# A change to a kernel

A Trainium2 kernel in Tile. Each change is traced through the code before it is run; then its result is given, and at the end why.

## The inputs

From the reference program:

~~~python
D_MODEL = 1024
BATCH = 1
SEQ = 2048
DEPTH = 2
GRID_W = 64
CTX_LEN = 256
EPS = 1e-6
N_DIR = 2
CONV_K = 3
SSD_HEADS = 6
SSD_HEAD_DIM = 64
SSD_GROUPS = 2
SSD_HPG = SSD_HEADS // SSD_GROUPS
SSD_STATE = 64
SSD_CHUNK = 128
SSD_WIDTH = SSD_HEADS * SSD_HEAD_DIM
GDN_HEADS = 4
GDN_HEAD_DIM = 64
GDN_CHUNK = 64
GDN_WIDTH = GDN_HEADS * GDN_HEAD_DIM
ATTN_Q_HEADS = 6
ATTN_KV_HEADS = 2
ATTN_GROUP = ATTN_Q_HEADS // ATTN_KV_HEADS
ATTN_HEAD_DIM = 64
ATTN_WIDTH = ATTN_Q_HEADS * ATTN_HEAD_DIM
ATTN_KV_WIDTH = ATTN_KV_HEADS * ATTN_HEAD_DIM
ATTN_BLOCK = 128
ROPE_THETA = 10000.0
D_MIX = SSD_WIDTH + GDN_WIDTH + ATTN_WIDTH
CONV_SPLITS = (SSD_WIDTH, SSD_GROUPS * SSD_STATE, SSD_GROUPS * SSD_STATE, GDN_WIDTH, GDN_WIDTH, GDN_WIDTH)
CONV_DIM = sum(CONV_SPLITS)
PROJ_SPLITS = (CONV_DIM, SSD_WIDTH, N_DIR * SSD_HEADS, GDN_WIDTH, N_DIR * GDN_HEADS, N_DIR * GDN_HEADS,
               ATTN_WIDTH, ATTN_KV_WIDTH, ATTN_KV_WIDTH, ATTN_WIDTH)
def setup_inputs(seed: int = 0) -> dict:
    key = jax.random.key(seed)
    ks = jax.random.split(key, 24)
    f32 = jnp.float32
    def nrm(k, shape, s):
        return jax.random.normal(k, shape, f32) * s
    def dt_bias_init(k, shape):
        dt = jnp.exp(jax.random.uniform(k, shape, f32, math.log(1e-3), math.log(1e-1)))
        return dt + jnp.log(-jnp.expm1(-dt))
    return {
        'x': nrm(ks[0], (BATCH, SEQ, D_MODEL), 1.0),
        'c': nrm(ks[1], (BATCH, D_MODEL), 1.0),
        'ctx': nrm(ks[2], (BATCH, CTX_LEN, D_MODEL), 1.0),
        'c_ctx': nrm(ks[3], (D_MODEL,), 1.0),
        'norm_w': 1.0 + nrm(ks[4], (DEPTH, D_MODEL), 0.02),
        'w_mod': nrm(ks[5], (DEPTH, D_MODEL, 3 * D_MODEL), D_MODEL ** -0.5),
        'b_mod': nrm(ks[6], (DEPTH, 3 * D_MODEL), 0.01),
        'w_in': nrm(ks[7], (DEPTH, D_MODEL, PROJ_DIM), D_MODEL ** -0.5),
        'conv_w': nrm(ks[8], (DEPTH, CONV_K, CONV_DIM), CONV_K ** -0.5),
        'conv_b': nrm(ks[9], (DEPTH, CONV_DIM), 0.01),
        'ssd_A_log': jnp.log(jax.random.uniform(ks[10], (DEPTH, N_DIR, SSD_HEADS), f32, 1.0, 16.0)),
        'ssd_dt_bias': dt_bias_init(ks[11], (DEPTH, N_DIR, SSD_HEADS)),
        'ssd_D': 1.0 + nrm(ks[12], (DEPTH, SSD_HEADS), 0.1),
        'ssd_norm_w': 1.0 + nrm(ks[13], (DEPTH, SSD_WIDTH), 0.02),
        'gdn_A_log': jnp.log(jax.random.uniform(ks[14], (DEPTH, N_DIR, GDN_HEADS), f32, 1.0, 16.0)),
        'gdn_dt_bias': dt_bias_init(ks[15], (DEPTH, N_DIR, GDN_HEADS)),
        'gdn_norm_w': 1.0 + nrm(ks[16], (DEPTH, GDN_HEAD_DIM), 0.02),
        'q_norm_w': 1.0 + nrm(ks[17], (DEPTH, ATTN_HEAD_DIM), 0.02),
        'k_norm_w': 1.0 + nrm(ks[18], (DEPTH, ATTN_HEAD_DIM), 0.02),
        'w_out': nrm(ks[19], (DEPTH, D_MIX, D_MODEL), D_MIX ** -0.5),
    }
def setup_inputs(seed=0):
    import zlib
    import numpy as np
    out = dict(_drawn_inputs(seed))
    spreads = {}
    factors = {'ctx': 3.143,
     'norm_w': 3.513,
     'b_mod': 3.564,
     'conv_b': 8.0,
     'ssd_D': 22.448,
     'ssd_norm_w': 14.906,
     'gdn_norm_w': 8.0,
     'q_norm_w': 8.0,
     'k_norm_w': 8.0}
    for name, (base, spread) in spreads.items():
        noise = np.random.default_rng([zlib.crc32(name.encode()), seed]).standard_normal(out[name].shape)
        drawn = base * np.exp(spread * noise) if base else spread * noise
        out[name] = jnp.asarray(drawn.astype(out[name].dtype))
    for name, factor in factors.items():
        out[name] = (out[name] * factor).astype(out[name].dtype)
    return out
~~~

## The kernel

This version passes the check below. Parts that the changes do not touch are left out, as marked.

~~~python
from contextlib import ExitStack
import numpy as np
import concourse.bass as bass
import concourse.tile as tile
from concourse import mybir
from concourse._compat import with_exitstack
F32 = mybir.dt.float32
F32R = mybir.dt.float32r
AF = mybir.ActivationFunctionType
ALU = mybir.AluOpType
AX = mybir.AxisListType
PSUM = bass.MemoryType.PSUM
DRAM = bass.MemoryType.DRAM
P = 128
D = 1024
KD = D // P
LC, LX = 256, 2048
NTOK = LC + LX
NT = NTOK // P
TC = LC // P
DEPTH = 2
# ... lines 22 to 28 left out
HS, HG, HQ, HK = 6, 4, 6, 2
GRP = [(0, 6), (6, 6), (12, 6)]
GT = 768
def rev(t):
    return TC - 1 - t if t < TC else NT + TC - 1 - t
def _consts():
    k = np.arange(P)
    kk, ii = k[:, None], k[None, :]
    same = (kk // 64) == (ii // 64)
    loc = np.arange(64)[None, :]
    kl = kk % 64
    parts = dict(
        ident=np.eye(P),
# ... lines 42 to 44 left out
        ones=np.ones((P, P)),
# ... lines 46 to 54 left out
    return off, np.concatenate(arrs, axis=1)
# ... lines 56 to 68 left out
def hybrid_kernel(ctx, tc, x, c, ctx_in, c_ctx, norm_w, w_mod, b_mod, w_in, conv_w, conv_b, ssd_A_log,
# ... lines 70 to 72 left out
    const = ctx.enter_context(tc.tile_pool(reuse_waits="tile", name="const", bufs=1))
    lay = ctx.enter_context(tc.tile_pool(reuse_waits="tile", name="lay", bufs=2))
    dram = ctx.enter_context(tc.tile_pool(name="dram", bufs=1, space=DRAM))
# ... lines 76 to 79 left out
    def cc(n):
        o, w = C_OFF[n]
        return cst[:, o:o + w]
    ident = cc("ident")
    identr = const.tile([P, P], F32R, name="identr")
# ... lines 85 to 90 left out
    with tc.tile_pool(reuse_waits="tile", name="ini", bufs=1) as ini:
# ... lines 92 to 102 left out
    qt_d = dram.tile([P, HQ, NTOK], F32, name="qt_d")
# ... lines 104 to 112 left out
    sm_d = dram.tile([HQ * NTOK], F32, name="sm_d")
    xn_d = dram.tile([NT, P, 384], F32, name="xn_d")
    mx_d = dram.tile([D, NTOK], F32, name="mx_d")
# ... lines 116 to 132 left out
    def layer_vectors(l, L, ps=None):
        lv = L[0]
        with ExitStack() as vx:
            vp = vx.enter_context(tc.tile_pool(reuse_waits="tile", name="vec", bufs=1))
            if ps is None:
                pool = vx.enter_context(tc.tile_pool(reuse_waits="tile", name="vps0", bufs=1, space=PSUM, side="right"))
                ps = lambda name: pool.tile([P, 512], F32, name=name)
# ... lines 140 to 147 left out
            pt = ps("ptv")
# ... lines 149 to 154 left out
        for o, n, src in ((0, 12, ssd_dt_bias[l].rearrange("a b -> (a b)")),
                          (12, 8, gdn_dt_bias[l].rearrange("a b -> (a b)")),
                          (20, 12, ssd_A_log[l].rearrange("a b -> (a b)")),
                          (32, 8, gdn_A_log[l].rearrange("a b -> (a b)")), (40, 6, ssd_D[l])):
            nc.sync.dma_start(rowv[:, o:o + n], src[None, :].to_broadcast([P, n]))
        for a, src in enumerate((q_norm_w, k_norm_w)):
            nc.sync.dma_start(qkw[:, a, :], src[l:l + 1, :].to_broadcast([P, 64]))
    def modulation(l, L, ps=None, parts=(0, 1), hook=None, wmp=None):
        lv, mod, rowv, qkw = L
        last = l == DEPTH - 1
        wm = w_mod[l].rearrange("(p k) n -> p k n", k=KD)
        early = ps is None
        with ExitStack() as vx:
            if ps is None:
                pool = vx.enter_context(tc.tile_pool(reuse_waits="tile", name="vps1", bufs=1, space=PSUM, side="right"))
                ps = lambda name: pool.tile([P, 512], F32, name=name, bufs=2 if name == "pmv" else 1)
            if early:
                wmp = vx.enter_context(tc.tile_pool(reuse_waits="tile", name="wm", bufs=6, side="right"))
            for nb in (0, 2, 1, 3, 4, 5):
# ... lines 174 to 176 left out
                pm = ps("pmv")[0:4, :]
                kn = 2
                for kh in range(KD // kn):
                    if hook and nb == 0 and kh == 3:
                        hook()
                    ks = slice(kn * kh, kn * kh + kn)
# ... lines 183 to 187 left out
                    eng = nc.gpsimd if kh % 2 == 1 else nc.vector
# ... lines 189 to 194 left out
                nc.vector.tensor_copy(mr, pm)
                two = cc("two")[0:4, :]
                if nb < 4:
                    pt = ps("pmt")[:, 0:8]
                    for j in range(4):
                        nc.tensor.matmul(pt[:, 2 * j:2 * j + 2], mr[:, j * P:(j + 1) * P], two, start=True, stop=True)
                    mt = mod[nb % 2][:, 4 * (nb // 2):4 * (nb // 2) + 4, :]
                    nc.vector.tensor_tensor(out=mt, in0=pt.rearrange("p (j c) -> p j c", c=2),
                                            in1=lv[:, 4 * nb:4 * nb + 4, None].to_broadcast([P, 4, 2]), op=ALU.add)
                    if nb >= 2:
                        nc.vector.scalar_tensor_tensor(out=mt, in0=mt, scalar=1.0,
                                                       in1=lv[:, 16 + 4 * nb:20 + 4 * nb, None].to_broadcast([P, 4, 2]), op0=ALU.add, op1=ALU.mult)
                else:
                    pt = ps("pmt")[0:2, :]
                    nc.tensor.matmul(pt, two, mr, start=True, stop=True)
                    bg = wmp.tile([2, 512], F32, name="bg", bufs=1)
                    nc.sync.dma_start(bg, b_mod[l:l + 1, ns].to_broadcast([2, 512]))
                    nc.vector.tensor_tensor(out=bg, in0=pt, in1=bg, op=ALU.add)
                    nc.sync.dma_start(gt_d[l, :, (nb - 4) * 512:(nb - 3) * 512], bg)
                yield
    for l in range(DEPTH):
        last = l == DEPTH - 1
        if l == 0:
            L = layer_tiles()
            def first():
                constants()
                layer_vectors(0, L)
            for _ in modulation(0, L, parts=(0,), hook=first):
                pass
            layer_rows(0, L)
        lv, mod, rowv, qkw = L
        kvx = ExitStack()
# ... lines 227 to 233 stand in the diff
            npool = ax.enter_context(tc.tile_pool(reuse_waits="tile", name="np", bufs=2))
            hp = ax.enter_context(tc.tile_pool(reuse_waits="tile", name="hp", bufs=1))
            wtp = ax.enter_context(tc.tile_pool(reuse_waits="tile", name="wtp", bufs=2))
            wp = ax.enter_context(tc.tile_pool(reuse_waits="tile", name="wp", bufs=2))
            cp = ax.enter_context(tc.tile_pool(reuse_waits="tile", name="cp", bufs=2))
            ptr = ax.enter_context(tc.tile_pool(reuse_waits="tile", name="ptr", bufs=3, space=PSUM))
            pmm = ax.enter_context(tc.tile_pool(reuse_waits="tile", name="pmm", bufs=5, space=PSUM))
            halo = hp.tile([P, NM, 2], F32, name="halo")
# ... lines 242 to 248 left out
            def qk_tile(t, ps, h0, nh):
                W = nh * 64
                sq = npool.tile([P, 5, 64], F32, name="qsq", tag="qsq", bufs=1)
                nc.scalar.activation(out=sq[:, :nh, :].rearrange("p h d -> p (h d)"), in_=ps[:, :W], func=AF.Square)
                ss = npool.tile([P, 2, 5], F32, name="qss")
                nc.vector.tensor_reduce(ss[:, 0, :nh], sq[:, :nh, :], axis=AX.X, op=ALU.add)
                nc.vector.tensor_scalar(out=ss[:, 0, :nh], in0=ss[:, 0, :nh], scalar1=1.0 / 64, scalar2=EPS,
                                        op0=ALU.mult, op1=ALU.add)
                rsqrt(ss[:, 1, :nh], ss[:, 0, :nh], nh)
                xq = npool.tile([P, 5, 64], F32, name="xq")
                nc.vector.tensor_tensor(out=xq[:, :nh, :], in0=ps[:, :W].rearrange("p (h d) -> p h d", d=64),
                                        in1=ss[:, 1, :nh, None].to_broadcast([P, nh, 64]), op=ALU.mult)
                nq = min(nh, HQ - h0)
                for a, (b, e) in enumerate(((0, nq), (nq, nh))):
                    if e > b:
                        nc.gpsimd.tensor_tensor(out=xq[:, b:e, :], in0=xq[:, b:e, :], in1=qkw[:, a:a + 1, :].to_broadcast([P, e - b, 64]), op=ALU.mult)
                if t >= TC:
                    rp = npool.tile([P, 2, 64], F32, name="rp")
                    nc.scalar.dma_start(rp, rope_in[(t - TC) * P:(t - TC + 1) * P, :].rearrange("p (a d) -> p a d", a=2))
# ... lines 268 to 284 left out
                    nc.vector.tensor_copy(hl[:, 3:5, 1, 0:1], cc("ones")[:, 0:2, None])
                qo = npool.tile([P, 5, P], F32R, name="qo", bufs=1)
                ts = slice(t * P, (t + 1) * P)
                for a, b in ((0, 3), (3, 5)):
                    pt = ptr.tile([P, 4, P], F32R, name="ptq", tag="pt")
# ... lines 290 to 301 left out
            def prep(t0, tb):
                j = 1 if t0 + tb < TC else 0
                xs = []
                for u in range(2):
# ... lines 306 to 311 left out
                    nc.vector.tensor_scalar(out=ss[:, 0:1], in0=ss[:, 0:1], scalar1=1.0 / D, scalar2=EPS,
                                            op0=ALU.mult, op1=ALU.add)
                    rsqrt(ss[:, 1:2], ss[:, 0:1], 1)
                    nc.vector.tensor_scalar(out=xt, in0=xt, scalar1=ss[:, 1:2], scalar2=None, op0=ALU.mult)
                    xs.append(xt)
                sl = slice(tb * P, tb * P + 256)
                for k2 in range(KD // 2):
                    pt = ptr.tile([P, 2, 256], F32, name="pt")
                    for kq in range(2):
                        k = 2 * k2 + kq
                        for u in range(2):
                            nc.tensor.transpose(pt[:, kq, u * P:(u + 1) * P], xs[u][:, k * P:(k + 1) * P], ident)
                    ht = xp.tile([P, 2, 256], F32, name="ht")
                    for kq in range(2):
                        k = 2 * k2 + kq
                        nc.scalar.activation(out=ht[:, kq, :], in_=pt[:, kq, :], func=AF.Identity,
                                             bias=mod[k // 4][:, k % 4, j:j + 1], scale=mod[k // 4][:, 4 + k % 4, j:j + 1])
                    ks = slice(2 * k2, 2 * k2 + 2)
                    nc.vector.tensor_copy(hi[:, ks, sl], ht)
                    nc.vector.tensor_tensor(out=lo[:, ks, sl], in0=ht, in1=hi[:, ks, sl].bitcast(F32), op=ALU.subtract)
            def load_w(c0, w):
                wh = wp.tile([P, KD, w], F32R, name="wh", tag="wh")
                wl = wp.tile([P, KD, w], F32R, name="wl", tag="wl")
                for kh in range(2):
                    ks = slice(4 * kh, 4 * kh + 4)
                    wt = wtp.tile([P, 4, w], F32, name="wt", tag="wt")
                    nc.sync.dma_start(wt, w_l[:, ks, c0:c0 + w])
                    nc.scalar.copy(out=wh[:, ks, :], in_=wt)
                    nc.vector.tensor_tensor(out=wl[:, ks, :], in0=wt, in1=wh[:, ks, :].bitcast(F32), op=ALU.subtract)
                return wh, wl
            with (tc.high_priority() if l else ExitStack()):
                prep(0, 0)
            w_first = load_w(*blocks[0][1:3])
            prep(0, 2)
# ... lines 346 to 353 stand in the diff
                            t = t0 + u
                            if bi == len(blocks) - 1 and g < 2 and u in (2, 4):
                                prep(GRP[g + 1][0], u - 2)
                            if last and t < TC and arg in (0, 2):
                                continue
                            ps = pmm.tile([P, w], F32, name="ps", tag="ps")
                            n = 0
                            for k in range(KD):
                                a = slice(u * P, (u + 1) * P)
                                for hh, ww in ((hi, wh), (hi, wl), (lo, wh)):
                                    nc.tensor.matmul(ps, hh[:, k, a], ww[:, k, :], start=(n == 0), stop=(n == 3 * KD - 1))
                                    n += 1
                            if arg < 2:
                                zw = 334 if arg == 0 else 50
                                zn = cp.tile([P, 334], F32, name="zn", tag="zn")
                                if arg == 0:
                                    nc.scalar.activation(out=zn, in_=ps, func=AF.Tanh, scale=0.5)
                                    nc.vector.scalar_tensor_tensor(out=zn, in0=zn, scalar=1.0, in1=ps, op0=ALU.add, op1=ALU.mult)
                                    nc.sync.dma_start(zn_d[t, :, 0:334], zn)
                                else:
                                    nc.vector.tensor_copy(gates[:, t, 0:6], ps[:, 50:56])
                                    nc.vector.tensor_copy(gates[:, rev(t), 6:12], ps[:, 56:62])
                                    nc.vector.tensor_copy(gates[:, t, 12:16], ps[:, 318:322])
                                    nc.vector.tensor_copy(gates[:, rev(t), 16:20], ps[:, 322:326])
                                    nc.vector.tensor_copy(gates[:, t, 20:28], ps[:, 326:334])
                                    if last and t < TC:
                                        continue
                                    for o0, s0, n0 in ((0, 0, 50), (50, 62, 256)):
                                        nc.scalar.activation(out=zn[:, o0:o0 + n0], in_=ps[:, s0:s0 + n0], func=AF.Tanh, scale=0.5)
                                        nc.vector.scalar_tensor_tensor(out=zn[:, o0:o0 + n0], in0=zn[:, o0:o0 + n0], scalar=1.0,
                                                                       in1=ps[:, s0:s0 + n0], op0=ALU.add, op1=ALU.mult)
                                    nc.sync.dma_start(zn_d[t, :, 334:640], zn[:, 0:306])
                            else:
# ... lines 387 to 394 stand in the diff
                    else:
                        for m in range(w // P):
                            ch = c0 // P + m
                            if kind == "t":
                                W = GT + 3
                                raw = cp.tile([P, W], F32, name="raw")
                                o = 2
                                if g == 0:
# ... lines 403 to 408 left out
                            for sb, (s0, sn) in enumerate(((0, 256), (256, 512)) if g == 0 else ((0, 384), (384, 384))):
                                if last and g == 0 and sb == 0 and (kind == "z" or ch in (4, 5, 6)):
# ... lines 411 to 413 left out
                                ps = pmm.tile([P, sn], F32, name="ps", tag="ps")
                                n = 0
                                for k in range(KD):
                                    for ww, hh in ((wh, hi), (wh, lo), (wl, hi)):
                                        nc.tensor.matmul(ps, ww[:, k, m * P:(m + 1) * P], hh[:, k, s0:s0 + sn],
                                                         start=(n == 0), stop=(n == 3 * KD - 1))
                                        n += 1
                                if kind == "z":
                                    z = cp.tile([P, 512], F32, name="z", tag="z", bufs=1)
                                    nc.scalar.activation(out=z[:, :sn], in_=ps, func=AF.Tanh, scale=0.5)
                                    nc.vector.scalar_tensor_tensor(out=z[:, :sn], in0=z[:, :sn], scalar=1.0, in1=ps,
                                                                   op0=ALU.add, op1=ALU.mult)
                                    nc.sync.dma_start(zt_d[(arg + m) * P:(arg + m + 1) * P,
                                                           t0 * P + s0:t0 * P + s0 + sn], z[:, :sn])
                                else:
                                    d0 = s0 + 2 if g else s0 + 1 + sb
                                    nc.scalar.copy(out=raw[:, d0:d0 + sn], in_=ps)
                            if kind == "t":
                                nc.gpsimd.tensor_copy(halo[:, ch, :], raw[:, 768:770])
                                n0 = GT if g < 2 else GT + 1
                                acc = cp.tile([P, GT + 1], F32, name="acc", tag="acc", bufs=1)
                                th = cp.tile([P, GT + 1], F32, name="th", bufs=1)
                                nc.vector.tensor_scalar(out=acc[:, :n0], in0=raw[:, 1:1 + n0], scalar1=lv[:, 43 + ch:44 + ch],
                                                        scalar2=lv[:, 65 + ch:66 + ch], op0=ALU.mult, op1=ALU.add)
                                nc.vector.scalar_tensor_tensor(out=acc[:, :n0], in0=raw[:, 0:n0], scalar=lv[:, 32 + ch:33 + ch],
                                                               in1=acc[:, :n0], op0=ALU.mult, op1=ALU.add)
                                nc.vector.scalar_tensor_tensor(out=acc[:, :n0], in0=raw[:, 2:2 + n0], scalar=lv[:, 54 + ch:55 + ch],
                                                               in1=acc[:, :n0], op0=ALU.mult, op1=ALU.add)
                                nc.scalar.activation(out=th[:, :n0], in_=acc[:, :n0], func=AF.Tanh)
                                nc.vector.scalar_tensor_tensor(out=th[:, :n0], in0=th[:, :n0], scalar=1.0, in1=acc[:, :n0],
                                                               op0=ALU.add, op1=ALU.mult)
                                r0 = slice(ch * P, (ch + 1) * P)
                                if g == 0:
                                    nc.sync.dma_start(cv_d[r0, 0:256], th[:, 0:256])
                                    nc.sync.dma_start(cv_d[r0, 256:767], th[:, 257:768])
                                else:
                                    b0 = t0 * P - 1
                                    nc.sync.dma_start(cv_d[r0, b0:b0 + n0], th[:, :n0])
# ... lines 452 to 459 stand in the diff
            def banks(nx, n):
                psx.close()
                psg[:] = [nx and psx.enter_context(tc.tile_pool(reuse_waits="tile", name="ps_x", bufs=nx, space=PSUM)),
                          psx.enter_context(tc.tile_pool(reuse_waits="tile", name="ps_g", bufs=n, space=PSUM)), 0]
# ... lines 464 to 538 stand in the diff
            def load_wo():
                wsp = bx.enter_context(tc.tile_pool(reuse_waits="tile", name="wsp", bufs=5, side="right"))
                dpool.append(wsp)
                dw = bx.enter_context(tc.tile_pool(reuse_waits="tile", name="dw", bufs=1, side="right"))
                wo = w_out[l].rearrange("(k p) n -> p k n", p=P)
                raw = []
                for k in range(KD):
                    ws = wsp.tile([P, D], F32, name="ws", tag="ws")
                    nc.sync.dma_start(ws, wo[:, k, :])
                    raw.append(ws)
                    if k >= 5 - 1:
                        split_wo(dw, raw.pop(0))
                    yield
                while raw:
                    split_wo(dw, raw.pop(0))
            def split_wo(dw, ws):
                k = len(woh)
                woh.append(dw.tile([P, D], F32R, name=f"woh{k}"))
                wol.append(dw.tile([P, D], F32R, name=f"wol{k}"))
                nc.scalar.copy(out=woh[k], in_=ws)
                nc.vector.tensor_tensor(out=wol[k], in0=ws, in1=woh[k].bitcast(F32), op=ALU.subtract)
            def sslot(name):
                return ps_s.tile([P, 512], F32, name=name, tag="s")
            def next_layer():
                if not last:
                    Ln.append(layer_tiles())
                    layer_vectors(l + 1, Ln[0], ps=sslot)
                    yield
# ... lines 567 to 577 stand in the diff
                    fl = slice(HQ * q0, HQ * (q0 + qn))
                    nc.sync.dma_start(sm[:, :w], sm_d[fl].rearrange("(p w) -> p w", w=w))
                    nc.vector.reciprocal(sm[:, :w], sm[:, :w])
                    nc.sync.dma_start(sr_d[fl].rearrange("(p w) -> p w", w=w), sm[:, :w])
                def adv(gs, n):
                    while n and gs:
                        if next(gs[0], gs) is gs:
                            gs.pop(0)
                        else:
                            n -= 1
                side_work = load_wo()
                with tc.high_priority():
# ... lines 590 to 616 stand in the diff
                for _ in side_work:
                    pass
            gpx = bx.enter_context(ExitStack())
            gp = gpx.enter_context(tc.tile_pool(reuse_waits="tile", name="gp", bufs=1))
            gqx = ExitStack()
            gq = gqx.enter_context(tc.tile_pool(reuse_waits="tile", name="gq", bufs=1))
            ot0 = TC if last else 0
            sp = gq.tile([P, NT, 20], F32, name="sp")
# ... lines 625 to 627 left out
            be = gq.tile([P, NT, 8], F32, name="be")
# ... lines 629 to 633 left out
            def gating():
                with tc.tile_pool(reuse_waits="tile", name="gw", bufs=1) as gw:
                    xg = gw.tile([P, NT, 20], F32, name="xg")
                    nc.vector.tensor_tensor(out=xg, in0=gates[:, :, 0:20], in1=rowv[:, None, 0:20].to_broadcast([P, NT, 20]), op=ALU.add)
                    e = gw.tile([P, NT, 20], F32, name="e")
                    nc.scalar.activation(out=e, in_=xg, func=AF.Abs)
                    nc.scalar.activation(out=e, in_=e, func=AF.Exp, scale=-1.0)
                    u = gw.tile([P, NT, 20], F32, name="u")
                    nc.vector.tensor_scalar(out=u, in0=e, scalar1=2.0, scalar2=None, op0=ALU.add)
# ... lines 643 to 664 left out
                    def sums(mask, o, n):
                        pa = slot("pa")
                        nc.tensor.matmul(pa[:, 0:NT * n], mask, al[:, :, o:o + n], start=True, stop=True)
                        return pa[:, 0:NT * n].rearrange("p (t h) -> p t h", h=n)
# ... lines 669 to 691 left out
                    for ch in range(2):
                        pv = sums(cc("par")[:, ch:ch + 1].to_broadcast([P, P]), 12, 8)
# ... lines 694 to 696 left out
                    for d, (m, m2, o) in enumerate((("lef", "suf", 0), ("geb", "sub", 6))):
                        nc.scalar.activation(out=ecum[:, :, o:o + 6], in_=sums(cc(m), o, 6), func=AF.Exp)
                        nc.scalar.activation(out=dtd[:, :, o:o + 6], in_=sums(cc(m2), o, 6), func=AF.Exp)
                        pv = sums(cc("ones"), o, 6)
# ... lines 701 to 704 left out
            def ssd_states(S):
                with tc.tile_pool(reuse_waits="tile", name="sw1", bufs=2) as sw:
                    nc.gpsimd.memset(S[:, 0, :, :], 0.0)
                    for t in range(NT):
                        xb = sw.tile([P, 4, P], F32, name="xb")
                        nc.sync.dma_start(xb, cv_d[0:512, t * P:(t + 1) * P].rearrange("(m p) n -> p m n", p=P))
                        pt = slot("pt")
# ... lines 712 to 722 left out
                        pst = slot("pst")
# ... lines 724 to 737 left out
            def ssd_out(S):
                with tc.tile_pool(reuse_waits="tile", name="sw2", bufs=2) as sw:
# ... lines 740 to 799 left out
                    def back(t, yf):
                        pt = slot("pt")
# ... lines 802 to 817 left out
            def gdn_pre(rq, tiles, gw):
                def front(t):
# ... lines 820 to 828 left out
                    pt = slot("ptg")
# ... lines 830 to 857 left out
                def back(t, kq, kv_, pre, ee):
                    tsl = slice(t * P, (t + 1) * P)
                    wo_ = t >= ot0
                    pv = slot("ptv")
# ... lines 862 to 895 left out
            def gdn_solve(t0, ntl):
                np_ = ntl * 16
                with tc.tile_pool(reuse_waits="tile", name="gs", bufs=1, side="right") as gs:
                    N = gs.tile([P, 32, 32], F32, name="N")
                    B = gs.tile([P, 2, 32], F32, name="B")
                    X = gs.tile([P, 2, 32, 32], F32, name="X")
# ... lines 902 to 926 left out
            def gdn_chain(rq):
# ... lines 928 to 935 left out
                with ExitStack() as gx:
                    gr = gx.enter_context(tc.tile_pool(reuse_waits="tile", name="gr2", bufs=1))
                    gw = gx.enter_context(tc.tile_pool(reuse_waits="tile", name="gw2", bufs=2))
# ... lines 939 to 944 left out
                    def prep(u):
# ... lines 946 to 978 left out
                        pv = slot("pv")
# ... lines 980 to 1049 left out
                    pend = None
                    nxt = prep(0)
                    for u in range(NT):
# ... lines 1053 to 1056 left out
                        pend = (u, ox) if ox is not None else None
                    gdn_out(*pend, rq, gw)
            def gdn_out(u, oxs, rq, gw):
# ... lines 1060 to 1064 left out
                for d, t in enumerate(tl):
                    nc.sync.dma_start(zz[:, d], zn_d[t, :, 384:640].rearrange("p (h d) -> p h d", d=64))
                    nc.gpsimd.tensor_tensor(out=ox[d], in0=op_[:, d].rearrange("p (h n) -> p h n", n=64), in1=ox[d], op=ALU.add)
# ... lines 1068 to 1070 left out
                    nc.vector.tensor_reduce(ss[:, 0, d, :], sq, axis=AX.X, op=ALU.add)
# ... lines 1072 to 1076 left out
                nc.vector.tensor_scalar(out=s0, in0=s0, scalar1=1.0 / 64, scalar2=EPS, op0=ALU.mult, op1=ALU.add)
                rsqrt(s1, s0, 8)
                nc.vector.tensor_tensor(out=s1, in0=s1, in1=rf, op=ALU.mult)
                pt = slot("pto")
                for d in range(2):
                    nc.gpsimd.tensor_tensor(out=zz[:, d], in0=zz[:, d], in1=ss[:, 1, d, :, None].to_broadcast([P, 4, 64]), op=ALU.mult)
                    nc.vector.tensor_tensor(out=ox[d], in0=ox[d], in1=zz[:, d], op=ALU.mult)
                    for m in range(2):
                        nc.tensor.transpose(pt[:, (2 * d + m) * P:(2 * d + m + 1) * P], ox[d][:, 2 * m:2 * m + 2, :].rearrange("p h n -> p (h n)"), ident)
                mt = gw.tile([P, 4, P], F32, name="mto")
                nc.scalar.activation(out=mt.rearrange("p m n -> p (m n)"), in_=pt, func=AF.Copy, scale=lv[:, 79:80])
                for d, t in enumerate(tl):
                    nc.sync.dma_start(mx_d[384:640, t * P:(t + 1) * P].rearrange("(m p) n -> p m n", p=P), mt[:, 2 * d:2 * d + 2])
            gating()
            rq = gp.tile([P, NT, 4], F32, name="rq")
            with tc.tile_pool(reuse_waits="tile", name="gw1", bufs=2, side="right") as gw:
                for t0, ntl in ((0, 2), (2, 8), (10, 8)):
                    gdn_pre(rq, range(t0, t0 + ntl), gw)
                    gdn_solve(t0, ntl)
            with tc.tile_pool(reuse_waits="tile", name="sr", bufs=1) as sr:
                S = sr.tile([P, NT, 2, 192], F32, name="S")
                ssd_states(S)
# ... lines 1099 to 1107 stand in the diff
            gpx.close()
            splx.close()
            if not last:
                kvx.close()
                wmp = bx.enter_context(tc.tile_pool(reuse_waits="tile", name="wm", bufs=4))
            dp0 = bx.enter_context(tc.tile_pool(reuse_waits="tile", name="dp0", bufs=2, side="right"))
            dp = bx.enter_context(tc.tile_pool(reuse_waits="tile", name="dp", bufs=2))
            def load_mix(t):
                ts = slice(t * P, (t + 1) * P)
                parts = []
                for c, (k0, k1) in enumerate(((0, 5), (5, 8))):
                    pl_ = (dp0, dp)[c]
                    mt = pl_.tile([P, k1 - k0, P], F32, name=f"mt{c}", bufs=1)
                    nc.sync.dma_start(mt, mx_d[k0 * P:k1 * P, ts].rearrange("(k p) n -> p k n", p=P))
                    if c == 1:
# ... lines 1123 to 1125 left out
                        q0, qn = (0, LC) if t < TC else (LC + (t - TC) // 4 * 512, 512)
                        sv = sr_d[HQ * q0:HQ * (q0 + qn)].rearrange("(m a n) -> a m n", a=2, n=qn)[:, :, t * P - q0:(t + 1) * P - q0]
# ... lines 1128 to 1132 left out
                    nc.scalar.copy(out=mh, in_=mt)
                    ml = pl_.tile([P, k1 - k0, P], F32R, name=f"ml{c}")
                    nc.vector.tensor_tensor(out=ml, in0=mt, in1=mh.bitcast(F32), op=ALU.subtract)
                    parts += [(mh[:, k], ml[:, k]) for k in range(k1 - k0)]
                return parts
            def project(ps, mix, n):
                for k, (mh, ml) in enumerate(mix):
                    for i, (a, w) in enumerate(((mh, woh), (mh, wol), (ml, woh))):
# ... lines 1141 to 1157 left out
            pend, ahead = [], next_layer()
# ... lines 1159 to 1186 left out
def kernel(**inputs):
# ... lines 1188 to 1195 left out
    for name, a in given:
        arrays[f"in_{name}_dram"] = a
        args.append(nc.dram_tensor(f"in_{name}_dram", a.shape, _mybir.dt.from_np(a.dtype), kind="ExternalInput").ap())
    for i, (shape, dtype) in enumerate(_OUTS):
        dt = _mybir.dt.from_np(np.dtype(dtype))
        args.append(nc.dram_tensor(f"out_{i}_dram", shape, dt, kind="ExternalOutput").ap())
# ... lines 1202 to 1206 left out
~~~

## The check

Each version is built for the chip and then run in the instruction-level simulator with its race detector on. The run must end, and the outputs must be finite and agree with the reference within bounds. A version can fail by a data race, a semaphore race, a deadlock, NaN or inf, wrong values, a read of memory that it has not written, or a refusal by the build. The simulator fills memory that was never written with NaN and refuses most reads of bytes that still belong to an earlier tile. Tile gives a tile its slot at its first write; tiles of one tag take their slots in the order in which the code first writes them, while other ready work may be reordered; a deadlock over slots is found when the kernel is built. The race detector takes semaphore waits and drains, with what follows from them, as order. Queue order serves between TensorE's matmuls and transposes, except in the row-tile case below; on another engine it does not order a compute instruction's write after an earlier compute instruction's read, whatever the distance. It also counts as data races, when nothing orders them, two engines on one PSUM bank and 32-partition quadrant, reads included; two matmuls from different row tiles of one tiling mode into one bank and quadrant; and two Pool instructions in which different Q7 cores both read or both write the same 16 partitions, the cores being counted from each operand's start partition. A wait on an engine's compute instruction covers its earlier compute instructions. Most reads of SBUF or PSUM bytes last written under another tensor's name are refused, padding included.

## Change 1, to the kernel above

~~~diff
--- before.py
+++ after.py
@@ -227,7 +227,7 @@
         kv = kvx.enter_context(tc.tile_pool(reuse_waits="tile", name="kv", bufs=1, side="right" if l % 2 else "left"))
         khh = kv.tile([P, HK, NTOK], F32R, name="khh")
         klo = kv.tile([65, HK, NTOK], F32R, name="klo")
-        v1 = kv.tile([P, NT, 129], F32, name="v1")
+        v1 = kv.tile([P, NT, P], F32, name="v1")
         gates = lay.tile([P, NT, 28], F32, name="gates", bufs=1)
         with ExitStack() as ax:
             xp = ax.enter_context(tc.tile_pool(reuse_waits="tile", name="xp", bufs=2))
@@ -346,8 +346,6 @@
             prep(0, 4)
             for g, (t0, ntl) in enumerate(GRP):
                 for bi, (kind, c0, w, arg) in enumerate(blocks):
-                    if g == 0 and bi == 3:
-                        nc.gpsimd.tensor_copy(v1[:, :, 64:65], cc("ones")[:, None, 0:1].to_broadcast([P, NT, 1]))
                     wh, wl = load_w(c0, w) if g or bi else w_first
                     if kind == "n":
                         for u in range(ntl):
@@ -387,8 +385,7 @@
                                 if arg == 2:
                                     qk_tile(t, ps, 0, 5)
                                 else:
-                                    nc.vector.tensor_copy(v1[:, t, 0:64], ps[:, 192:256])
-                                    nc.vector.tensor_copy(v1[:, t, 65:129], ps[:, 256:320])
+                                    nc.vector.tensor_copy(v1[:, t, :], ps[:, 192:320])
                                     qk_tile(t, ps, 5, 3)
                         if bi == len(blocks) - 1 and g < 2:
                             prep(GRP[g + 1][0], 4)
@@ -452,8 +449,7 @@
         with ExitStack() as bx:
             splx = bx.enter_context(ExitStack())
             ap_ = splx.enter_context(tc.tile_pool(reuse_waits="tile", name="ap", bufs=2))
-            spl = splx.enter_context(tc.tile_pool(reuse_waits="tile", name="spl", bufs=2))
-            vh = []
+            apz = splx.enter_context(tc.tile_pool(reuse_waits="tile", name="apz", bufs=1))
             ps_s = bx.enter_context(tc.tile_pool(reuse_waits="tile", name="ps_s", bufs=3, space=PSUM))
             ps_o = bx.enter_context(tc.tile_pool(reuse_waits="tile", name="ps_o", bufs=1, space=PSUM))
             psx, psg = bx.enter_context(ExitStack()), []
@@ -464,75 +460,98 @@
             def slot(name):
                 return psg[1].tile([P, 512], F32, name=name, tag="g")
             def aslot(name):
-                psg[2] += 1
-                if psg[0] and psg[2] > 60 and psg[2] % 4 == 0:
-                    return psg[0].tile([P, 512], F32, name=name, tag="x")
                 return ps_s.tile([P, 512], F32, name=name, tag="s")
-            banks(1, 3)
-            def unit_max(h, q0, qn, k0t, k1t, st):
-                kvh = h // 3
-                q2 = ap_.tile([P, 512], F32R, name="q2", bufs=3)
+            banks(0, 3)
+            nmz = apz.tile([P, 2, 4, 65], F32R, name="nmz")
+            nc.gpsimd.memset(nmz.bitcast(F32), 0.0)
+            def unit_max(pr, q0, qn, k0t, k1t, st):
+                h0, nu = 2 * pr, qn // P
+                q2 = ap_.tile([P, 2, 512], F32R, name="q2", bufs=3)
+                qm = ap_.tile([65, 2, 512], F32R, name="qm", bufs=3)
                 with tc.high_priority():
-                    nc.sync.dma_start(q2[:, :qn].bitcast(F32), qt_d[:, h, q0:q0 + qn])
-                qm = ap_.tile([65, 512], F32R, name="qm", bufs=3)
-                nc.gpsimd.tensor_copy(qm[0:64, :qn], q2[0:64, :qn].bitcast(F32))
+                    nc.sync.dma_start(q2[:, :, :qn].bitcast(F32), qt_d[:, h0:h0 + 2, q0:q0 + qn])
+                    nc.sync.dma_start(qm[0:64, :, :qn].bitcast(F32), qt_d[0:64, h0:h0 + 2, q0:q0 + qn])
                 st.update(q2=q2, qm=qm)
                 kn = (k1t - k0t) * P
                 pieces = [(a, min(512, kn - a)) for a in range(0, kn, 512)]
-                nm = ap_.tile([P, 4], F32, name="nm")
-                for u in range(qn // P):
-                    mx = ap_.tile([P, 8], F32, name="mx", bufs=4)
-                    for i, (a, n) in enumerate(pieces):
-                        pq = aslot("pq")
-                        nc.tensor.matmul(pq[:, :n], q2[:, u * P:(u + 1) * P], khh[:, kvh, k0t * P + a:k0t * P + a + n],
-                                         start=True, stop=True)
-                        nc.vector.tensor_reduce(mx[:, i:i + 1], pq[:, :n], axis=AX.X, op=ALU.max)
-                        yield
-                    nc.vector.tensor_reduce(nm[:, u:u + 1], mx[:, 0:len(pieces)], axis=AX.X, op=ALU.max)
-                nc.vector.tensor_scalar(out=nm[:, :qn // P], in0=nm[:, :qn // P], scalar1=-1.0, scalar2=None, op0=ALU.mult)
+                mx = ap_.tile([P, 2, 4, 5], F32, name="mx")
+                for j in range(2):
+                    kvh = (h0 + j) // 3
+                    for u in range(nu):
+                        for i, (a, n) in enumerate(pieces):
+                            pq = aslot("pq")
+                            nc.tensor.matmul(pq[:, :n], q2[:, j, u * P:(u + 1) * P], khh[:, kvh, k0t * P + a:k0t * P + a + n],
+                                             start=True, stop=True)
+                            nc.vector.tensor_reduce(mx[:, j, u, i:i + 1], pq[:, :n], axis=AX.X, op=ALU.max)
+                            yield
+                for j in range(2):
+                    nc.vector.tensor_reduce(nmz[:, j, 0:nu, 64:65], mx[:, j, 0:nu, 0:len(pieces)], axis=AX.X, op=ALU.max, negate=True)
                 for _ in range(3):
                     yield
-                pm = aslot("pm")
-                for u in range(qn // P):
-                    nc.tensor.matmul(pm[64:65, u * P:(u + 1) * P], nm[:, u:u + 1], ident, start=True, stop=True)
-                nc.vector.tensor_copy(qm[64:65, :qn], pm[64:65, :qn])
+                for j in range(2):
+                    pm = aslot("pm")
+                    for u in range(nu):
+                        nc.tensor.matmul(pm[0:65, u * P:(u + 1) * P], nmz[:, j, u, :], identr, start=True, stop=True)
+                    nc.scalar.copy(out=qm[64:65, j, :qn], in_=pm[64:65, :qn])
                 yield
-            def unit_main(h, q0, qn, k0t, k1t, st, sp=()):
-                kvh = h // 3
+            def unit_main(pr, q0, qn, k0t, k1t, st, how):
+                h0 = 2 * pr
+                kvh = (h0 // 3, (h0 + 1) // 3)
                 q2, qm = st["q2"], st["qm"]
                 po = ps_o.tile([P, 512], F32, name="po", tag="po")
-                pend = []
+                pl = ps_o.tile([P, 512], F32, name="pl", tag="pl")
+                ones = cc("ones")[:, 0:64]
+                half = (slice(0, 64), slice(64, 128))
+                pend, held, acc = [], {}, {}
+                plan = [how(kt - k0t) for kt in range(k0t, k1t)]
+                n_pl = plan.count("P") + len({e for e in plan if e != "P"})
+                done = [0]
+                def sums(src):
+                    for j in range(2):
+                        nc.tensor.matmul(pl[half[j], :qn], ones, src[:, j, :qn], start=(done[0] == 0), stop=(done[0] == n_pl - 1))
+                    done[0] += 1
                 def pv():
-                    kt, pe, ph, pl = pend.pop(0)
-                    vs = slice(kvh * 64, kvh * 64 + 65)
-                    ops = [(v1, pe)] if ph is None else [(vh[0], ph), (vh[1], ph), (vh[0], pl)]
-                    for j, (v, p) in enumerate(ops):
-                        nc.tensor.matmul(po[0:65, :qn], v[:, kt, vs], p[:, :qn], start=(kt == k0t and j == 0),
-                                         stop=(kt == k1t - 1 and j == len(ops) - 1))
+                    kt, pe = pend.pop(0)
+                    for j in range(2):
+                        nc.tensor.matmul(po[half[j], :qn], v1[:, kt, kvh[j] * 64:kvh[j] * 64 + 64], pe[:, j, :qn],
+                                         start=(kt == k0t), stop=(kt == k1t - 1))
+                    if plan[kt - k0t] == "P":
+                        sums(pe)
                 for kt in range(k0t, k1t):
                     ks = slice(kt * P, (kt + 1) * P)
-                    pt = aslot("pst")
-                    nc.tensor.matmul(pt[:, :qn], khh[:, kvh, ks], q2[:, :qn], start=True, stop=False)
-                    nc.tensor.matmul(pt[:, :qn], klo[:, kvh, ks], qm[:, :qn], start=False, stop=True)
-                    pe = ap_.tile([P, 512], F32, name="pe", bufs=4)
-                    nc.scalar.activation(out=pe[:, :qn], in_=pt[:, :qn], func=AF.Exp, scale=0.125)
-                    ph = pl = None
-                    if kt in sp:
-                        ph = spl.tile([P, 512], F32R, name="ph", bufs=2)
-                        pl = spl.tile([P, 512], F32R, name="pl", bufs=2)
-                        nc.scalar.copy(out=ph, in_=pe)
-                        nc.vector.tensor_tensor(out=pl, in0=pe, in1=ph.bitcast(F32), op=ALU.subtract)
-                    pend.append((kt, pe, ph, pl))
-                    if len(pend) > (3 if sp else 1):
+                    pe = ap_.tile([P, 2, 512], F32, name="pe", bufs=5)
+                    for j in range(2):
+                        pt = aslot("pst")
+                        nc.tensor.matmul(pt[:, :qn], khh[:, kvh[j], ks], q2[:, j, :qn], start=True, stop=False)
+                        nc.tensor.matmul(pt[:, :qn], klo[:, kvh[j], ks], qm[:, j, :qn], start=False, stop=True)
+                        nc.scalar.activation(out=pe[:, j, :qn], in_=pt[:, :qn], func=AF.Exp, scale=0.125)
+                    e = plan[kt - k0t]
+                    if e != "P":
+                        eng = nc.gpsimd if e == "G" else nc.vector
+                        if e in acc:
+                            eng.tensor_tensor(out=acc[e][:, :, :qn], in0=acc[e][:, :, :qn], in1=pe[:, :, :qn], op=ALU.add)
+                        elif e in held:
+                            acc[e] = ap_.tile([P, 2, 512], F32, name="acc" + e, bufs=1)
+                            eng.tensor_tensor(out=acc[e][:, :, :qn], in0=held[e][:, :, :qn], in1=pe[:, :, :qn], op=ALU.add)
+                        else:
+                            held[e] = pe
+                    pend.append((kt, pe))
+                    if len(pend) >= 4:
+                        pv()
                         pv()
                     yield
                 while pend:
                     pv()
-                os_ = ap_.tile([65, 512], F32, name="os_", bufs=1)
-                nc.scalar.copy(out=os_[:, :qn], in_=po[0:65, :qn])
-                ob, sb_ = (0, 64) if kvh == 0 else (1, 0)
-                nc.sync.dma_start(sm_d[None, HQ * q0 + h * qn:HQ * q0 + (h + 1) * qn], os_[sb_:sb_ + 1, :qn])
-                nc.sync.dma_start(mx_d[640 + h * 64:704 + h * 64, q0:q0 + qn], os_[ob:ob + 64, :qn])
+                for e in held:
+                    sums(acc.get(e, held[e]))
+                os_ = ap_.tile([P, 512], F32, name="os_", bufs=1)
+                nc.scalar.copy(out=os_[:, :qn], in_=po[:, :qn])
+                sm_ = ap_.tile([65, 512], F32, name="sm_", bufs=1)
+                nc.scalar.copy(out=sm_[:, :qn], in_=pl[0:65, :qn])
+                for j in range(2):
+                    f0 = HQ * q0 + (h0 + j) * qn
+                    nc.sync.dma_start(sm_d[None, f0:f0 + qn], sm_[64 * j:64 * j + 1, :qn])
+                nc.sync.dma_start(mx_d[640 + h0 * 64:768 + h0 * 64, q0:q0 + qn], os_[:, :qn])
                 yield
             Ln = []
             woh, wol, gate, dpool = [], [], [], []
@@ -567,11 +586,15 @@
                     yield from modulation(l + 1, Ln[0], ps=sslot, wmp=wmp)
                     layer_rows(l + 1, Ln[0])
             def attention():
-                big = [(h, LC + qb * 512, 512, 0, NT) for qb in range(LX // 512) for h in range(HQ)]
-                small = [] if last else [(h, 0, LC, 0, TC) for h in range(HQ)]
+                big = [(pr, LC + qb * 512, 512, 0, NT) for qb in range(LX // 512) for pr in range(HQ // 2)]
+                small = [] if last else [(pr, 0, LC, 0, TC) for pr in range(HQ // 2)]
                 sb, ss_ = [{} for _ in big], [{} for _ in small]
                 mb = [unit_max(*un, st) for un, st in zip(big, sb)]
                 ms = [unit_max(*un, st) for un, st in zip(small, ss_)]
+                def early(k):
+                    return "P"
+                def late(k):
+                    return "V" if k % 4 == 3 else "G"
                 def inv(q0, qn):
                     w = HQ * qn // P
                     sm = ap_.tile([P, 24], F32, name="sm", bufs=2)
@@ -590,27 +613,22 @@
                     for _ in mb[0]:
                         pass
                 for i, un in enumerate(big):
-                    if i == 13:
-                        for _ in range(2):
-                            vh.append(spl.tile([P, NT, 129], F32R, name=f"vh{len(vh)}", bufs=1))
-                        nc.scalar.copy(out=vh[0], in_=v1)
-                        nc.vector.tensor_tensor(out=vh[1], in0=v1, in1=vh[0].bitcast(F32), op=ALU.subtract)
-                    spn = () if i < 13 else range(NT)
                     nxt = ms[i:i + 1] + mb[i + 1:i + 2]
-                    left = (21 + 3) * (i + 1 < len(big)) + 3 * (i < len(small))
+                    left = 43 * (i + 1 < len(big)) + 7 * (i < len(small))
                     done = 0
-                    for j, _ in enumerate(unit_main(*un, sb[i], spn)):
-                        want = left * (j + 1) // (NT - 4)
+                    for j, _ in enumerate(unit_main(*un, sb[i], early if i < 4 else late)):
+                        want = left * (j + 1) // (NT - 2)
                         adv(nxt, want - done)
                         done = max(done, want)
                     adv(nxt, 99)
                     if i < len(small):
-                        for _ in unit_main(*small[i], ss_[i]):
+                        for _ in unit_main(*small[i], ss_[i], early):
                             pass
-                    if i >= 14:
-                        next(side_work, None)
-                    if i % HQ == HQ - 1:
-                        if small and i == HQ - 1:
+                    if i >= 7:
+                        for _ in range(2):
+                            next(side_work, None)
+                    if i % 3 == 2:
+                        if small and i == 2:
                             inv(0, LC)
                         inv(big[i][1], 512)
                     yield
@@ -1099,9 +1117,9 @@
                 ssd_out(S)
             gqx.close()
             att = attention()
-            for _ in range(8):
+            for _ in range(4):
                 next(att)
-            banks(0, 4)
+            banks(0, 3)
             gdn_chain(rq)
             for _ in att:
                 pass
~~~

### Trace

1. The hunks in order.
- `v1` shrinks from [P, NT, 129] to [P, NT, 128]; the GpSimd ones column goes; one copy `ps[:, 192:320]` replaces two.
- Pool `spl` and `vh` go; pool `apz` (bufs=1) comes.
- `aslot` always uses `ps_s`, tag "s"; the first `banks` call becomes (0, 3); new `nmz` [P, 2, 4, 65] F32R, zeroed by GpSimd.
- `unit_max` handles a head pair: `q2` [P, 2, 512], `qm` [65, 2, 512] filled by DMA, `mx` [P, 2, 4, 5], maxima into `nmz` column 64, `pm[0:65]` matmuls against `identr`.
- `unit_main`: `po` holds two heads on partition halves, new PSUM tag "pl", `pe` [P, 2, 512] bufs=5, `held`, `accG`, `accV`, `os_`, `sm_`, DMAs into `sm_d` and `mx_d`.
- `attention`: 12 big and up to 3 small units, plans `early` and `late`, new pacing, `inv` at `i % 3 == 2`.
- Driver: 4 calls of `next(att)`, then `banks(0, 3)`.

2. PSUM banks: `ps_s` 3, `ps_o` tags "po" and "pl" 2, `ps_g` 3, `ps_x` none. Total 8, the full count. Before the change it was 3+1+1+3 and then 3+1+4, also 8. It fits exactly.

3. SBUF bytes per partition, in `ap` and its neighbour pool.
- New, `sm` apart: `q2` 12288, `qm` 12288, `pe` 20480, `accG` and `accV` 8192, `os_` 2048, `sm_` 2048, `mx` 320, `nmz` 2080; sum 59744.
- Old, `sm` apart: `q2` 6144, `qm` 6144, `pe` 8192, `os_` 2048, `mx` and `nm` 160, `ph` and `pl` 8192, `vh` 2 × 9288 = 18576; sum 49456.
- Growth is about 10 KiB, in pools that stay open through `gdn_pre`, the SSD stages and `gdn_chain`. The tiles of those stages are left out, so the total cannot be formed and the question stays open.

4. `v1`: old columns 0:64 came from `ps[:, 192:256]` and 65:129 from `ps[:, 256:320]`. New columns 64:128 hold kv head 1, and `v1[:, kt, kvh[j] * 64:kvh[j] * 64 + 64]` reads 0:64 or 64:128. Pairs give `kvh` (0,0), (0,1), (1,1), equal to h // 3 for heads 0 to 5. The skip `arg in (0, 2)` does not cover this branch, so all 18 tiles are written. The removed GpSimd copy ordered only reads of column 64.

5. Who writes `nmz` before `nmz[:, j, u, :]` is read? The memset covers all 65 columns. Column 64 gets the negated maximum for u < nu, and the matmuls read only u < nu. `mx[:, j, 0:nu, 0:len(pieces)]` is read where written: kn = 2304 gives 5 pieces (last 256 wide), matching dim 5; a small unit has 1 piece, nu = 2. The output `pm[0:65]` starts at partition 0 with M = 65; row 64 is the negated maximum, rows 0:64 are zeros nobody reads. Both operands are F32R. The fill of `identr` is among the lines left out.

6. Can two `unit_max` generators clobber the single `nmz`? `adv` runs `gs[0]` to exhaustion before the next starts, and `adv(nxt, 99)` finishes both. So in code order each unit's writes of column 64 are followed by its own `pm` matmuls before the next unit's writes, and these accesses to one tile are tracked dependencies. Yields: big 2·4·5+3+1 = 44, small 2·2·1+3+1 = 8; `left` uses 43 and 7, one fewer each, as the old 24 against 4·5+4 = 24 and 3 against 6 were only pacing. The remainder is drained by the 99.

7. Precision of the shift: the maximum is rounded to F32R in `nmz` and again in `qm[64:65]`. The old code also rounded it when copying into F32R `qm`. The same shift enters numerator and denominator, so it cancels; a relative rounding of a score, times 0.125, leaves `Exp` finite.

8. `qm[0:64]` by DMA through `.bitcast(F32)`: same dtype on both sides, no cast, legal on the sync queue. The old copy took `q2[0:64]`, itself `qt_d[0:64, h]`; the new source is those bytes. `qo` is F32R, which suggests already rounded values, but the store into `qt_d` is left out. Row 64 comes from ScalarE, partition 64 to 64, a disjoint row.

9. `pe` slots, bufs=5, plan `late`: k = 0,1,2 G, 3 V, 4 to 6 G, 7 V.
- kt 0: `held["G"]` = pe0. kt 1: `accG` = pe0 + pe1.
- kt 3: `held["V"]` = pe3; `pend` reaches 4, `pv` for 0 and 1. kt 4: pe4 takes the fifth slot.
- kt 5: pe5 needs a slot; pe0 and pe1 have all readers written earlier. `pv` for 2 and 3.
- kt 6: live pe3, 4, 5, 6. kt 7: pe7 is the fifth; then `accV` = pe3 + pe7 frees pe3.
The last reader of pe3 is at kt 7. From there at most 4 are pending. `acc.get(e, held[e])` returns the accumulator, so no held tile is read at the end. No slot cycle forms.

10. Accumulation flags. `po[0:64]` and `po[64:128]` are two groups in one bank. The Trainium skill, PSUM — Partial Sum Buffer, states that `first_mm` clears bits only on the quadrants written and that groups in different quadrants are independent: quadrants 0–1 against 2–3. Both have K = 128, so they differ in column tile, not row tile. For `pl`: `early` gives n_pl = 18 (small: 2) with 18 (2) calls of `sums`; `late` gives 0 + 2 with 2 calls. `start` falls on call 0 for both halves, since `done` rises after the j loop. An F32 matmul at output partition 64 stood in the old `pm[64:65]` line with M = 1; M = 64 fits two whole quadrants.

11. GpSimd adds: `accG` and `pe` are SBUF, all operands start at partition 0, so each Q7 core keeps its 16 partitions. `accG` and `accV` are separate tags. bufs=1 is released by `sums` of the same unit before the next unit's first write.

12. Outputs. `sm_` copies `pl[0:65]`, all written; row 0 is head h0, row 64 head h0+1. Offsets `HQ * q0 + (h0 + j) * qn` match the old layout. `mx_d` rows 640+64·h0 to 768+64·h0 give 640:768, 768:896, 896:1024. Both PSUM reads are ScalarE, after the last matmul of that tile.

13. `inv` runs at i = 2, 5, 8, 11, each after the three pairs of a query block; smalls run at i = 0, 1, 2, before `inv(0, LC)` at i = 2. `side_work` gets 10 calls for 8 yields; the default `None` absorbs the excess. `q2`/`qm` live: current, small, next = 3 slots; the small's slot at i = 1 reuses big 0's, whose readers are done. `gdn_chain` now has 3 "g" banks, not 4; its body is left out, so a need for four live slots cannot be tested.

14. No fault follows from the printed lines. Open, in order met: SBUF room with 10 KiB more, then `gdn_chain` on 3 banks; both rest on unseen lines. The riskiest new access is the held pe3, closed by the `elif e in held` add at kt 7 within five slots. The forecast is a pass.

Verdict before the run: it passes the check (chance of passing: 66 in 100).

### Result

The version passed the check. It also gave the right result on a Trainium2 chip.

## Why change 1 passed

A near version deadlocked:

~~~text
DeadlockException: Deadlock detected!
Tile q2_11067 (needed by I-11069, InstDMACopy from kernel.py::472) is waiting for a slot of tag 'q2' (without tag= or offset=, a tile's tag is its name) of pool 'ap' (bufs=2); all of that tag's slots are held by q2_10872, q2_11022.
Tile qm_11068 (needed by I-11070, InstDMACopy from kernel.py::473) is waiting for a slot of tag 'qm' (without tag= or offset=, a tile's tag is its name) of pool 'ap' (bufs=2); all of that tag's slots are held by qm_10873, qm_11023.
If the tiles on a line above must be live at the same time, raise bufs= for their tag or give some of them another tag.
[cut]
~~~

From that version to this one:

~~~diff
--- before.py
+++ after.py
@@ -467,6 +467,6 @@
             def unit_max(pr, q0, qn, k0t, k1t, st):
                 h0, nu = 2 * pr, qn // P
-                q2 = ap_.tile([P, 2, 512], F32R, name="q2")
-                qm = ap_.tile([65, 2, 512], F32R, name="qm")
+                q2 = ap_.tile([P, 2, 512], F32R, name="q2", bufs=3)
+                qm = ap_.tile([65, 2, 512], F32R, name="qm", bufs=3)
                 with tc.high_priority():
                     nc.sync.dma_start(q2[:, :, :qn].bitcast(F32), qt_d[:, h0:h0 + 2, q0:q0 + qn])
~~~

The tightest place is the slot count of `q2` and `qm`. The check states that tiles of one tag are first written in code order; a slot returns only after its tile's last reader.

At i = 0 in the first layer, `nxt = ms[i:i + 1] + mb[i + 1:i + 2]` is advanced inside `unit_main` of big 0. With `left` = 50, `want` runs 3, 6, 9. The small unit has 8 yields, so the ninth advance, after key tile 2, starts big 1. Three `q2` tiles are then live: big 0's, read by the remaining `pst` matmuls; small 0's, whose last readers, its own `pst` matmuls, come only after that loop; and big 1's. `qm` has the same three. `bufs=3` on both lines fits them exactly.

The near version took the pool's `bufs=2`. Its message shows `q2_11067` waiting on `q2_10872, q2_11022` and `qm_11068` on `qm_10873, qm_11023`, in code order big 1 behind big 0 and small 0. The printed message is cut, and the code closes the cycle. Big 1's first `pq` needs its `q2`, and `pq` shares tag "s" with `pst`. Big 0's `pst` tiles from key tile 3 on cannot be written before it, so big 0's `q2` is never released. That deadlock is found at build time and yields no program.

The trace in hindsight. Step 13 decided it with "current, small, next = 3 slots", but did not trace the cycle through tag "s". Step 14 named the held pe3 as riskiest; no run with fewer `pe` slots is shown.

Step 6 is false in "The remainder is drained by the 99". `want` divides by 16 over 19 yields, so at j = 16 it reaches 53 against 52 yields, or 45 against 44. Every yield is consumed inside the loop.

Steps 3, 5, 8 and 13 rested on left-out lines: SBUF total, `identr` fill, `qt_d` store, `gdn_chain`. The pass settles the SBUF room and the three "g" banks; the chip run settles the F32R DMA into `qm`.

To carry over. When generators are interleaved so that later units load their tiles while the current unit still reads its own, count the tiles of each tag live at the point of deepest overlap and compare with that tag's `bufs`. Follow any second tag the units share, since its write order can turn a shortage into a deadlock.
